# A change to a kernel

A Trainium2 kernel in raw Bass. Each change is traced through the code before it is run; then its result is given, and at the end why.

## The inputs

From the reference program:

~~~python
D_MODEL = 1024
BATCH = 1
SEQ = 256
DEPTH = 2
CHUNK = 64
Q_BLOCK = 128
HEAD_DIM = 64
N_HEADS_FOX = 6
N_HEADS_SB = 5
N_HEADS_DSA = 5
W_FOX = N_HEADS_FOX * HEAD_DIM
W_SB = N_HEADS_SB * HEAD_DIM
W_DSA = N_HEADS_DSA * HEAD_DIM
KV_LATENT = 128
N_IDX_HEADS = 4
IDX_DIM = 64
TOPK_MAX = 256
ROPE_THETA = 500000.0
ROPE_DIM = HEAD_DIM // 4
D_FF = 2816
N_BRANCH = 3
EPS = 1e-6
D_IN = 3 * W_FOX + N_HEADS_FOX + 3 * W_SB + W_DSA + KV_LATENT + N_IDX_HEADS * IDX_DIM + IDX_DIM + N_IDX_HEADS + N_BRANCH * D_MODEL
SWA_Q_HEADS = 8
SWA_KV_HEADS = 2
SWA_WINDOW = 128
MOBA_HEADS = 8
MOBA_BLOCK = 256
MOBA_TOPK = 3
MOBA_Q_CHUNK = 32
D_FF_2 = 4 * D_MODEL
ROPE_THETA_2 = 10000.0
NORM_EPS = 1e-6
NEG_INF = -1e30
SWA_Q_W = SWA_Q_HEADS * HEAD_DIM
SWA_KV_W = SWA_KV_HEADS * HEAD_DIM
MOBA_W = MOBA_HEADS * HEAD_DIM
IN_SPLITS = [SWA_Q_W, SWA_KV_W, SWA_KV_W, MOBA_W, MOBA_W, MOBA_W, D_MODEL, D_MODEL]
IN_W = int(sum(IN_SPLITS))
_drawn_inputs = setup_inputs
def setup_inputs(seed=0):
    out = dict(first_inputs(seed))
    for name, value in second_inputs(seed + 1).items():
        if name != "x":
            out[name + "_2"] = value
    return out
def setup_inputs(seed=0):
    import zlib
    import numpy as np
    out = dict(_drawn_inputs(seed))
    spreads = {}
    factors = {'g_kv_latent': 7.096,
     'g_idx_k': 3.031,
     'g_ffn2': 4.048,
     'g_final': 2.805,
     'rms_mix_2': 8.0,
     'q_norm_swa_2': 8.0,
     'k_norm_swa_2': 8.0,
     'q_norm_moba_2': 8.0,
     'k_norm_moba_2': 8.0,
     'swa_sinks_2': 8.0}
    for name, (base, spread) in spreads.items():
        noise = np.random.default_rng([zlib.crc32(name.encode()), seed]).standard_normal(out[name].shape)
        drawn = base * np.exp(spread * noise) if base else spread * noise
        out[name] = __import__('jax').numpy.asarray(drawn.astype(out[name].dtype))
    for name, factor in factors.items():
        out[name] = (out[name] * factor).astype(out[name].dtype)
    return out
~~~

## The kernel

This version passes the check below. Parts that the changes do not touch are left out, as marked.

~~~python
from contextlib import ExitStack
import numpy as np
import concourse.bass as bass
from concourse import mybir
ALU = mybir.AluOpType
ACT = mybir.ActivationFunctionType
AX = mybir.AxisListType
F32 = mybir.dt.float32
F32R = mybir.dt.float32r
I32 = mybir.dt.int32
P = 128
SEQ, D, LAYERS = 256, 1024, 2
# ... lines 13 to 146 left out
        self.n += 1
def feed_forward_steps(eng, tiles, step, chain=None):
    for j in range(3):
        step(j, j % 2, None)
    turns = (tiles - 7) // 2
    before = chain.n if chain else 0
    per = chain.per if chain else 0
    with eng.Fori(0, turns) as i:
        if chain:
            chain.loop = i * per
        for u in range(2):
            step(i * 2 + 3 + u, (3 + u) % 2, i)
    if chain:
        assert chain.n - before == per, (chain.n - before, per)
        chain.loop = None
        chain.n = before + per * turns
    for j in range(3 + 2 * turns, tiles):
        step(j, j % 2, None)
assert (FF1 - 7) // 2 == ADA_CHUNKS - 1
def schedule1():
    items = [("ckv", 0), ("kv", 0), ("sb", 0), ("sb", 1), ("turn", 0), ("turn", 1), ("sb", 2), ("sb", 3)]
    items += [("idx", h) for h in range(IDX)]
    items += [("turn", 2), ("turn", 3)]
    items += [("fox", h) for h in range(FOX)]
    items += [("sb", 4)] + [("dsa", h) for h in range(DSA)]
    return items
def schedule2():
    items = [("turn", 0), ("turn", 1), ("swa", 0), ("swa", 1), ("turn", 2)]
    items += [("swa", h) for h in range(2, SWA)] + [("turn", h) for h in range(3, 7)]
    items += [("moba", h) for h in range(MOBA)]
    return items
GATE_TICKS = {1: [t for t in range(27) if t not in (17, 19, 23)],
              2: list(range(11)) + [15, 17, 19, 21, 23]}
def gate_of(blk, tick):
    return GATE_TICKS[blk].index(tick) if tick in GATE_TICKS[blk] else None
HEADS = ("fox", "sb", "dsa", "swa", "moba")
READ_BY = {"fox": "scores_taken", "sb": "scores_taken", "dsa": "scores_taken", "swa": "scores_taken",
           "moba": "scores_taken", "idx": "prep_copied", "ckv": "prep_copied", "kv": "prep_copied",
           "turn": "prep_copied"}
def paired(items, tick):
    kind, h = items[tick]
    return kind in HEADS + ("idx",) and h % 2 == 0 and tick + 1 < len(items) and items[tick + 1] == (kind, h + 1)
def heads_before(items, tick):
    back = [i for i in range(tick % 3, tick, 3) if items[i] and items[i][0] in HEADS]
    return count_upto(items, back[-1], lambda k: k in HEADS) if back else 0
def count_upto(items, tick, what):
    return sum(1 for x in items[:tick + 1] if x and what(x[0]))
def build(nc, a):
    with ExitStack() as ctx:
        start = 16512
        at = [start]
        def put(name, shape, dt=F32, where=None):
            size = int(np.prod(shape[1:])) * 4
            off = at[0] if where is None else where
            t = nc.alloc_sbuf_tensor_at(name, shape, dt, offset=off)
            if where is None:
                at[0] = off + (size + 31) // 32 * 32
            return t
        raw = [put(f"raw_{'ab'[k]}", [P, 2, (TA, TB)[k] * P]) for k in range(2)]
        whi = [put(f"weights_high_{'ab'[k]}", [P, 2, (TA, TB)[k] * P], F32R) for k in range(2)]
        wlo = [put(f"weights_low_{'ab'[k]}", [P, 2, (TA, TB)[k] * P], F32R) for k in range(2)]
        x = put("residual", [P, NT, D])
        hboth = put("h_high_low", [P, KD, 2, SEQ], F32R)
        hhi, hlo = hboth[:, :, 0, :], hboth[:, :, 1, :]
        consts = put("constants", [P, C_END])
        par = [put(f"layer_parameters_{i}", [P, max(P1_END, P2_END)]) for i in range(2)]
        small = put("small", [P, 64])
        ms = put("mean_squares", [P, 64])
        rs0 = put("rsqrt_guess", [P, 64])
        rt = put("rsqrt_temp", [P, 64])
        rstd = put("rstd", [P, 64])
        rowmax = put("negated_row_max", [P, 32, NT])
        rowsum = put("row_sums", [P, 32, NT])
        sinkexp = put("sink_exps", [P, 32, NT])
        csilu = put("silu_c", [P, KD])
        half_ms = put("half_mean_squares", [P, NT])
        mod_raw = put("modulation_sums", [P, LAYERS * MOD])
        mod = put("modulation_columns", [P, MOD])
        ncol = put("norm_columns", [P, 2 * KD])
        angle_temp = put("angle_temps", [P, 2, NT, 2, ROPE2])
# ... lines 227 to 240 stand in the diff
        up_low = put("up_low_products", [P, 2, 2, SEQ], F32, mid + 17408 + (KD + 3 * ADA_CHUNKS) * ADA * 4)
        up_sum = put("up_sums", [P, 2, 2, SEQ], F32, mid + 21504 + (KD + 3 * ADA_CHUNKS) * ADA * 4)
        ada_lo = put("ada_sums_low", [P, ADA_CHUNKS * ADA], F32R, mid + 17408 + (KD + 2 * ADA_CHUNKS) * ADA * 4)
        at[0] = mid
        tok1 = put("tokens_one", [P, NT, 4, 384])
        qk1 = put("q_k_turned_one", [P, 4, 3, SEQ])
        g1 = put("gates_one", [P, 24, SEQ])
        y1 = put("y_one", [P, NT, YT1 * P])
        tt1 = put("turned_one", [P, 7, SEQ])
        dup1 = put("index_and_latent_keys", [P, NT, 2, P])
        kvt = put("latent_turned", [P, SEQ])
        kvv = put("latent_k_v", [P, NT, P])
        fsp = put("forget_softplus", [P, 3, NT, FOX])
        fcol = put("forget_columns", [P, NT, 4, 32])
        frow = put("forget_rows", [P, SEQ], F32R)
        pick = put("forget_pick", [P, FOX, P], F32R)
        folded_id = put("folded_identity", [P, 32])
        iscore = put("index_scores", [P, 384])
        selmask = put("selection_mask", [P, 384])
        top8 = put("top_eight", [P, 8])
        sm = put("scores", [P, 3, 384])
        aux = put("softplus", [P, 2, 384])
        run = put("stick_sums", [P, 384])
        pts = put("probs_turned", [P, 2, 384])
        rope_tmp = put("rope_temp", [P, 4, NT, 5, ROPE1])
        end1 = at[0]
        at[0] = mid
        tok2 = put("tokens_two", [P, NT, W_IN2])
        tt2 = put("turned_two", [P, 14, SEQ])
        g2 = put("gates_two", [P, 16, SEQ])
        y2 = put("y_two", [P, NT, YT2 * P])
        dup2 = put("window_keys_doubled", [P, NT, 2, P])
        sm2 = put("scores_two", [P, 3, 384])
        pts2 = put("probs_turned_two", [P, 2, 384])
        rope_tmp2 = put("rope_temp_two", [P, 4, 16 * ROPE2])
        sq2 = put("squares_two", [P, 1024])
        diag = put("gain_diagonals", [P, 4, P])
        end2 = at[0]
        gtb = put("residual_gain", [P, D], F32, end2)
        gfin = put("final_gain", [P, D], F32, max(end1, end2 + 4096))
        assert mid + 25600 + (KD + 3 * ADA_CHUNKS) * ADA * 4 <= max(end1, end2)
        assert max(end1, end2 + 4096) + 4096 <= nc.sbuf_usable_end, (end1, end2)
        yhi = put("y_high", [P, YT1, SEQ], F32R, mid)
        ylo = put("y_low", [P, YT1, SEQ], F32R, mid + YT1 * SEQ * 4)
        mt = put("merge_terms", [P, 3, SEQ], F32, max(end1, end2) - 5 * SEQ * 4)
        msum = put("merge_sums", [P, 2, SEQ], F32, max(end1, end2) - 2 * SEQ * 4)
        ident = consts[:, C_ID:C_ID + P]
        ones = consts[:, C_U + P:C_U + 2 * P]
        def mask(c):
            return consts[:, c:c + 384]
        ps = ctx.enter_context(nc.psum_tensor("psum", [P, 8, 512], F32))
        def sem(name):
            return ctx.enter_context(nc.semaphore(name))
        land = [[sem(f"landed_{k}{u}") for u in range(2)] for k in "ab"]
        lo_ready = [sem("low_a_ready"), sem("low_b_ready")]
        layer_open = sem("layer_open")
        params_in, ada_in = [sem("params_in_0"), sem("params_in_1")], [sem("ada_in_0"), sem("ada_in_1")]
        small_in, x_in = sem("small_in"), [sem("x_in_0"), sem("x_in_1")]
        rope_in, ident_in, consts_in = sem("rope_in"), sem("identity_in"), sem("constants_in")
        ada_copied, ada_stored, mod_in = sem("ada_rows_copied"), sem("ada_rows_stored"), sem("modulation_in")
        ada_rows_out = nc.dram_tensor("modulation_scratch", (2 * LAYERS, ADA_ROWS * SEQ), F32).ap()
        final_gain_in, out_done = sem("final_gain_in"), sem("out_done")
        angles_ready, tables_ready = sem("angles_ready"), sem("tables_ready")
        setup_chain, setup_vector = sem("setup_chain"), sem("setup_vector")
        sets = [LayerSems(sem, parity) for parity in range(2)]
        layer_at = [0]
        def enter_layer(k):
            layer_at[0] = k
        def now():
            return sets[layer_at[0] % 2]
        def last_layer_sems():
            return sets[(layer_at[0] + 1) % 2]
        def pr():
            return par[layer_at[0] % 2]
        block = ctx.enter_context(nc.Block())
        segments = {
            1: [("ffn_a", FF1), ("proj", 8), ("gate", 8), ("up", 3), ("out", 3), ("ffn_b", FF1)],
            2: [("proj", 6), ("gate", 6), ("up", 3), ("out", 3), ("ffn", FF2)],
        }
        SL = {1: SLOTS1, 2: SLOTS2}
# ... lines 321 to 455 left out
        def _(pe):
# ... lines 457 to 509 left out
            def feed_forward(l, blk, n0, tiles, gates, extra={}):
# ... lines 511 to 534 left out
                def down(j, p, first_tile, last_tile):
                    wait_ffn_part(l, blk, 1, n0, j)
                    pe.wait_ge(now().gated_ready, g0 + j + 1)
                    for t in range(NT):
                        for h in range(2):
                            last_mm = mm3(ps[:, 4 + 2 * t + h, :], ghi[:, p, t * P:(t + 1) * P],
                                          glo[:, p, t * P:(t + 1) * P],
# ... lines 542 to 1184 left out
        def _(dve):
# ... lines 1186 to 1255 left out
            def feed_forward(l, blk, n0, tiles, gates, extra={}):
# ... lines 1257 to 1260 left out
                def step(j, p, turn):
                    gated = fa if gates == 2 or p == 0 else fq
                    closing = turn is None and j == tiles - 1
                    if gates == 2:
# ... lines 1265 to 1307 left out
                        chain.also(dve.tensor_copy(ghi[:, p, :], gated[:, :]))
# ... lines 1309 to 1312 left out
                        dve.tensor_tensor(glo[:, p, :], gated[:, :], ghi[:, p, :].bitcast(F32),
# ... lines 1314 to 1318 left out
                    elif closing:
                        dve.wait_ge(now().act_ready, e0 + 1)
                        chain(dve.tensor_tensor(gated[:, :], ex[:, p, :], ex[:, p, :], ALU.mult))
                        chain(dve.tensor_copy(ghi[:, p, :], gated[:, :]))
                        dve.tensor_tensor(glo[:, p, :], gated[:, :], ghi[:, p, :].bitcast(F32),
                                          ALU.subtract).then_inc(now().gated_ready, 1)
                    else:
# ... lines 1326 to 1329 left out
                        chain(dve.tensor_copy(ghi[:, p, :], gated[:, :]))
                        dve.tensor_tensor(glo[:, p, :], gated[:, :], ghi[:, p, :].bitcast(F32),
# ... lines 1332 to 1755 left out
def lay_out(inputs):
# ... lines 1757 to 1782 left out
    w, at, cut = inputs["w_in"], 0, {}
    for key, n in (("qa", 384), ("ka", 384), ("va", 384), ("fa", FOX), ("qb", 320), ("kb", 320), ("vb", 320),
                   ("qc", 320), ("ckv", 128), ("qi", 256), ("ki", 64), ("wi", IDX), ("gates", 3 * D)):
        cut[key] = w[:, :, at:at + n]
        at += n
# ... lines 1788 to 1870 left out
~~~

## The check

Each version is built for the chip and then run in the instruction-level simulator with its race detector on. The run must end, and the outputs must be finite and agree with the reference within bounds. A version can fail by a data race, a semaphore race, a deadlock, NaN or inf, wrong values, a read of memory that it has not written, or a refusal by the build. The simulator fills memory that was never written with NaN and refuses most reads of bytes that still belong to an earlier tile.

## Change 1, to the kernel above

~~~diff
--- before.py
+++ after.py
@@ -227,14 +227,15 @@
         rope2 = put("rope_tables_two", [P, NT, 2, ROPE2])
         pick_row = put("one_hot_columns", [P, 2 * ADA_ROWS - 1], F32R)
         ada_row = put("modulation_rows", [ADA_ROWS, SEQ])
-        mid = at[0]
+        mid = at[0] = (at[0] + 127) // 128 * 128
+        apart = (mid + 65536 + 2047) // 2048 * 2048
         xn = put("x_normed", [P, NT, D], F32, mid)
         ex = put("gate_activation", [P, 2, SEQ], F32, mid + 8192)
         modulated = put("modulated", [P, 2, 2, SEQ], F32, mid + 8192)
         fq = put("gate_part", [P, SEQ], F32, mid + 11264)
         fa = put("gated", [P, SEQ], F32, mid + 12288)
-        ghi = put("gated_high", [P, 2, SEQ], F32R, mid + 13312)
-        glo = put("gated_low", [P, 2, SEQ], F32R, mid + 15360)
+        ghi = put("gated_high", [P, 2, SEQ], F32R, apart)
+        glo = put("gated_low", [P, 2, SEQ], F32R, apart + 2048)
         ada_w = put("ada_weights", [P, 2, KD // 2, ADA], F32, mid + 17408)
         ada_acc = put("ada_sums", [P, ADA_CHUNKS * ADA], F32, mid + 17408 + KD * ADA * 4)
         ada_hi = put("ada_sums_high", [P, ADA_CHUNKS * ADA], F32R, mid + 17408 + (KD + ADA_CHUNKS) * ADA * 4)
~~~

### Trace

1. The diff, in order.
   - `mid` is rounded up to a multiple of 128, and `at[0]` follows. Everything placed from `mid` moves by at most 96 bytes, since `put` already rounds to 32.
   - A new Python number `apart = (mid + 65536 + 2047) // 2048 * 2048`.
   - `ghi` moves from mid+13312 to `apart`, and `glo` from mid+15360 to `apart + 2048`. Each is 2·256·4 = 2048 bytes per partition. No semaphore, shape, PSUM bank or instruction changes.

2. Rounding of `mid`. All offsets stay multiples of 32, so fp32 operands remain aligned as the Trainium skill's SBUF page requires. Both allocation runs start from `at[0] = mid`, so their relative layout is unchanged. Growth is at most 96 bytes. This closes.

3. Range of the new slots. `apart` − mid lies in [65536, 67584). `ghi` and `glo` together fill [a, a+4096) relative to mid, so bytes 67584 to 69632 are covered for every possible rounding. Two buffers of the same feed-forward cannot share these bytes unless their uses are ordered.

4. Attention tensors there. For block 1: `tok1` 12288, `qk1` 12288, `g1` 24576, which makes 49152; then `y1`, whose YT1 is not printed. With nine tiles `y1` takes 9216 and `tt1` 7168, ending at 65536. `dup1`, `kvt` and `kvv` then reach 69632. For block 2, `pts2` and `rope_tmp2` are near 64000 to 75264. Does this collide? The old slots overlay `qk1` and `tok2` in the same way, at phase boundaries. The synchronising lines are left out, so no finding is made here.

5. Feed-forward tensors there. `up_low` is at mid+17408+(KD+3·ADA_CHUNKS)·ADA·4. KD is 1024/128 = 8. The assertion `(FF1 - 7) // 2 == ADA_CHUNKS - 1` with 2816/128 = 22 tiles gives 15//2 = 7, hence ADA_CHUNKS = 8. The offset is therefore 17408 + 128·ADA. ADA itself is not printed.

6. Bounding ADA. The space assertion says 25600 + 128·ADA ≤ max(end1, end2) − mid. Continuing block 1 from about 69632: 160+1024+1024+3072+128+1536+1536+32+4608+3072+1536+3072+1280 (with ROPE1 = 8) ends at 91712, so ADA ≤ 516. The scratch has 2·LAYERS = 4 rows. The usual six modulation vectors per layer total 2·6·1024 = 12288 values, or 3072 per row, 12 rows of 256. Divided by eight chunks this gives ADA = 384. That is an inference, though it fits the bound.

7. Layout with ADA = 384, relative to mid: `ada_w` 17408–29696, `ada_acc` to 41984, `ada_hi` to 54272, `ada_lo` 54272–66560, `up_low` 66560–70656, `up_sum` 70656–74752. The range [a, a+4096) with a < 67584 always cuts `up_low`: bytes 67584–69632 are shared. If a < 66560 it also cuts the tail of `ada_lo`. The old slots, 13312–17408, ended exactly where `ada_w` begins and touched neither.

8. Is `up_low` live together with `ghi`? Its placement behind all the adaLN sums, which the loop interleaves with feed-forward tiles, and its two-parity shape point to the gated feed-forward. Its writing lines are left out. The printed side is this: DVE does `tensor_copy(ghi[:, p, :], gated[:, :])`, then the `glo` subtract, then increments `gated_ready`. PE in `down` waits `pe.wait_ge(now().gated_ready, g0 + j + 1)` and reads `ghi[:, p]` and `glo[:, p]`.

9. Trips. At j=0, p=0, `ghi` and `glo` are filled and PE begins `down`. The next tile, j=1, p=1, has its up products written to `up_low[:, 1]`, 68608–70656, while `glo` starts at a+2048, 67584 to 69631. At j=2 `up_low[:, 0]`, 66560–68608, is written while PE may still read tile 1's split. The `gated_ready` wait orders PE after the fill. It does not hold the writer of `up_low` back from PE's reads, since the `p` double buffer exists so that the next tile may start early. The middle trips in `Fori` repeat this; at the last, j=21, no later up tile follows.

10. Ungated `FF2`: the `closing` arm squares `ex` and uses no `up_low`. The overlap bites at least in block 1's gated feed-forwards, the first of which is `ffn_a`. End space: `apart + 4096` is below about mid+71680, under end1. No build refusal follows.

11. Weighing. Alignment and space close. The slots overlap `up_low`, and perhaps `ada_lo`, inside one feed-forward, with no printed wait for the new sharing. The first symptom forecast is a data race between PE reading the gated split and the next tile's up write; wrong values would come behind it. The doubt is the unprinted ADA: at 256, `up_sum` would end at 58368 and the move would be clear.

Verdict before the run: it fails with a data race (chance of passing: 23 in 100).

### Result

The version failed with a data race.

~~~text
RaceCondition: Single-core race (core 0)
WRITE(up_low_products_87) without proper synchronization with prior op READ(gated_low_83) which is PE instruction #106, but this WRITE is only synchronized with PE instructions through #94.
Prior Instruction I-1018 :  PE Matmult out=[dt.float32@psum_set+3584:[[4096, 128], [1, 512]]] in=[dt.float32r@weights_high_b_52_set+512:[[2048, 128], [1, 512]], dt.float32r@gated_low_83_set+128:[[512, 128], [1, 128]]] start_tensor_calc=False stop_tensor_calc=False tile_size=(128, 128) tile_position=(0, 0)  update:S[used_b_0]++1
Current Instruction I-10385 : ACT Activation wait:S[used_a_0]>=2 out=[dt.float32@up_low_products_87_set+512:[[1024, 128], [1, 512]]] in=[dt.float32@psum_set+1280:[[4096, 128], [512, 2], [1, 256]], 0, 1, 0] func=ActivationFunctionType.Copy  update:S[low_products_copied_0]++1
~~~

## Trying a fix

Steps 7 to 9 name this fault. PE #106 reads `gated_low`, plane 0, columns 128 to 255; ACT writes `up_low` plane 1 after `used_a_0`, ordered only through PE #94. This repair supplies bytes beyond `up_sum`; extra waits would serialise a needless sharing.

~~~diff
--- before.py
+++ after.py
@@ -229,5 +229,5 @@
         ada_row = put("modulation_rows", [ADA_ROWS, SEQ])
         mid = at[0] = (at[0] + 127) // 128 * 128
-        apart = (mid + 65536 + 2047) // 2048 * 2048
+        apart = (mid + 26112 + (KD + 3 * ADA_CHUNKS) * ADA * 4 + 2047) // 2048 * 2048
         xn = put("x_normed", [P, NT, D], F32, mid)
         ex = put("gate_activation", [P, 2, SEQ], F32, mid + 8192)
~~~

`up_sum` ends at 25600 plus the adaLN term, so the pair clears `up_low`, `up_sum` and `ada_lo` whatever ADA is. At ADA 384 it likely starts between 75264 and 77184, past `folded_id`, and ends by 81280, before `gtb` and `mt`. It now shares bytes with `iscore`, `selmask`, `top8`, `sm`, `sq2` and `diag`; their unprinted waits across phases, or a mask filled before `ffn_a`, are the remaining risk. No space total grows. Chance of passing: 73 in 100.

The patched version failed with a data race.

~~~text
RaceCondition: Single-core race (core 0)
WRITE(gated_low_83) without proper synchronization with prior op READ(gain_diagonals_120) which is PE instruction #8615, but this WRITE is only synchronized with PE instructions through #8602.
Prior Instruction I-8259 :  PE Matmult wait:S[diag_ready_0]>=3 out=[dt.float32@psum_set+1024:[[4096, 128], [1, 512]]] in=[dt.float32@gain_diagonals_120_set:[[512, 128], [1, 512]], dt.float32@constants_57_set+1792:[[1984, 128], [1, 128]]] start_tensor_calc=True stop_tensor_calc=True tile_size=(128, 128) tile_position=(0, 0)  update:S[spread_0]++1
Current Instruction I-15896 : DVE TensorTensor wait:S[dve_chain_0]>=138 out=[dt.float32r@gated_low_83_set+256:[[512, 128], [1, 256]]] in=[dt.float32@gate_part_80_set:[[256, 128], [1, 256]], dt.float32@gated_high_82_set+256:[[512, 128], [1, 256]]] op=AluOpType.subtract  update:S[gated_ready_0]++1
~~~

### A second try, on top of the first

The `up_low` race is gone; the first patch fell short because its rounding could carry the pair into `diag`. PE #8615 reads `gain_diagonals`; DVE then writes plane 1 of `gated_low`, ordered only through PE #8602. From `mid`, block 2's tensors likely put `rope_tmp2` at 67072, `sq2` at 75264 and `diag` from 79360 to 81408, taking W_IN2 2304, YT2 8 and ROPE2 32. At ADA 384 the slots start from 75264, and the 2048-byte rounding adds up to 1920, so their 4096 bytes can end at 81280. Without that rounding they end at 79360, where `diag` begins. `mid` is already a multiple of 128 and 26112 is 204 times 128, so alignment survives. Moving `diag` instead would shift `gtb` into `mt`; a wait would lean on left-out counts.

~~~diff
--- before.py
+++ after.py
@@ -229,5 +229,5 @@
         ada_row = put("modulation_rows", [ADA_ROWS, SEQ])
         mid = at[0] = (at[0] + 127) // 128 * 128
-        apart = (mid + 26112 + (KD + 3 * ADA_CHUNKS) * ADA * 4 + 2047) // 2048 * 2048
+        apart = mid + 26112 + (KD + 3 * ADA_CHUNKS) * ADA * 4
         xn = put("x_normed", [P, NT, D], F32, mid)
         ex = put("gate_activation", [P, 2, SEQ], F32, mid + 8192)
~~~

The pair should fill 75264 to 79360: 512 bytes beyond `up_sum`, past `folded_id`, and touching `diag` at its edge without overlap. In block 2 it then shares bytes with `sq2` alone, and in block 1 with `iscore`, `selmask`, `top8` and the front of `sm`. The fit has no slack, so a wrong inferred width would bring the race back, and an unprinted late reader of `sq2` could show. Space totals stay as they are. Chance of passing: 80 in 100.

The patched version passed the check.

The run confirms in the simulator (not on a chip) that neither reported race remains and that no other appears. The patch ends the sharing with `up_low` and `diag` without added order. It gives up the 2048-byte alignment. On the inferred layout the slots still share bytes with `sq2`, `iscore`, `selmask`, `top8` and `sm`. The waits that order those uses are left out, and only the clean run speaks for them. W_IN2, YT2, ROPE2 and ADA are guesses at left-out lines. "Moving `diag` instead would shift `gtb` into `mt`" is too broad: given an explicit `where`, `diag` leaves `at[0]` alone.

## Why change 1 failed

Two rules decide the case. Within a phase, a buffer's bytes must be clear of every live tensor, or a wait or an explicit drain must cover their last reader. Across phases, its first writer must be ordered after the last use of the tensor it overlays, and that tensor's next writer after the last use of the buffer. Before the change, the slots ended where `ada_w` begins, clear of `up_low`, and lay before `diag` too. The Trainium skill's architecture page says that engines run independently and that unsynchronised access to the same memory is a real hazard. A chip could therefore overwrite the split while PE reads it.

The trace in hindsight. The forecast was right. Steps 7 and 9 decided it: the slots cut `up_low`, and no wait holds its writer back from PE's reads of the split.

Step 6 rests on an inferred ADA, step 4 on an unprinted YT1, and steps 8, 9 and 10 partly on left-out writer and wait lines. The first result settles that the tensors overlap and that no wait orders them, so ADA = 256 is ruled out. It does not show whether `ada_lo` was also cut. On the inferred layout the patched version clears that too.

Step 4 left the attention tensors without a finding. In the first try, a slot that reached `diag`, which step 4 does not list, raced with PE's read of it.

To carry over. When a buffer is moved to a fixed offset over overlaid tensors, list every tensor that uses the new bytes, in the same phase and in the phases before and after it. For each, check that its next writer is ordered, directly or through other waits, after the last reader of the moved buffer. Here that reader increments `used_b`, and the wait on `used_a` for a count of 2 reached only an earlier PE instruction. Check also that the moved buffer's next writer is ordered after that tensor's last use. Count rounding at its worst case.
